# A change to a kernel

A Trainium2 kernel in raw Bass for eight cores. Each change is traced through the code before it is run; then its result is given, and at the end why.

## The inputs

From the reference program:

~~~python
D_MODEL = 1024
BATCH = 16
SEQ = 2048
DEPTH = 2
N_META = 16
BLOCK = 128
PAD_FRONT = BLOCK - N_META
ATT_HEADS = 8
ATT_KV_HEADS = 2
ATT_HEAD_DIM = 64
ATT_WIDTH = ATT_HEADS * ATT_HEAD_DIM
ATT_KV_WIDTH = ATT_KV_HEADS * ATT_HEAD_DIM
WINDOW = 128
N_BUCKETS = 32
MAX_EXACT = N_BUCKETS // 2
MAX_DISTANCE = 128
RET_HEADS = 4
RET_HEAD_DIM = 128
RET_WIDTH = RET_HEADS * RET_HEAD_DIM
ROT_BASE = 10000.0
CONV_WIDTH = 512
CONV_K = 3
N_BRANCH = 3
BRANCH_WIDTH = 512
SPLITS = (ATT_WIDTH, ATT_KV_WIDTH, ATT_KV_WIDTH, ATT_WIDTH,
          RET_WIDTH, RET_WIDTH, RET_WIDTH, RET_WIDTH,
          CONV_WIDTH, CONV_WIDTH, CONV_WIDTH, CONV_WIDTH,
          N_BRANCH * D_MODEL)
PROJ_WIDTH = 8448
RMS_EPS = 1e-6
GN_EPS = 1e-6
NEG_INF = -1e30
kernel_name = "hybrid_gated_swa_retention_shortconv"
def setup_inputs(seed: int = 0) -> dict:
    key = jax.random.key(seed)
    ks = jax.random.split(key, 10)
    f32 = jnp.float32
    x = jax.random.normal(ks[0], (BATCH, SEQ, D_MODEL), f32)
    meta_tokens = jax.random.normal(ks[1], (N_META, D_MODEL), f32)
    rel_bias = 0.1 * jax.random.normal(ks[2], (N_BUCKETS, ATT_HEADS), f32)
    norm_pre = 1.0 + 0.01 * jax.random.normal(ks[3], (DEPTH, D_MODEL), f32)
    w_in = jax.random.normal(ks[4], (DEPTH, D_MODEL, PROJ_WIDTH), f32) * (D_MODEL ** -0.5)
    conv_w = jax.random.normal(ks[5], (DEPTH, CONV_K, CONV_WIDTH), f32) * (CONV_K ** -0.5)
    attn_sinks = 0.5 * jax.random.normal(ks[6], (DEPTH, ATT_HEADS), f32)
    w_branch = jax.random.normal(ks[7], (DEPTH, N_BRANCH, BRANCH_WIDTH, D_MODEL), f32) * (BRANCH_WIDTH ** -0.5)
    w_out = jax.random.normal(ks[8], (DEPTH, D_MODEL, D_MODEL), f32) * (D_MODEL ** -0.5)
    norm_post = 1.0 + 0.01 * jax.random.normal(ks[9], (DEPTH, D_MODEL), f32)
    return {"x": x, "meta_tokens": meta_tokens, "rel_bias": rel_bias, "norm_pre": norm_pre,
            "w_in": w_in, "conv_w": conv_w, "attn_sinks": attn_sinks, "w_branch": w_branch,
            "w_out": w_out, "norm_post": norm_post}
~~~

## The kernel

This version passes the check below. Parts that the changes do not touch are left out, as marked.

~~~python
import math
from contextlib import ExitStack
import numpy as np
import concourse.bass as bass
import concourse.mybir as mybir
from concourse.bass_utils import run_bass_kernel_spmd
F32 = mybir.dt.float32
BF16 = mybir.dt.bfloat16
I32 = mybir.dt.int32
ALU = mybir.AluOpType
AF = mybir.ActivationFunctionType
AX = mybir.AxisListType
D = 1024
PW = 8448
NM = 16
NEG = -1.0e30
RMS_EPS = 1e-6
GN_EPS = 1e-6
N_CORES = 8
NB = 4
LG = [math.log1p(-(2.0 ** (-5.0 - h))) for h in range(4)]
G128 = [math.exp(128.0 * g) for g in LG]
GMETA = [math.exp((NM - 128.0) * g) for g in LG]
class Buf:
    __slots__ = ("name", "writers", "readers")
    def __init__(self, name=""):
        self.name = name
        self.writers = {}
        self.readers = {}
class DmaSem:
    def __init__(self, sem, group=False):
        self.sem = sem
        self.count = 0
        self.group = group
# ... lines 35 to 38 left out
    def __init__(self, t, b, sems=(), pool=None):
        self.t = t
        self.b = b
        self.sems = sems
        self.pool = pool
ENGS = ("pe", "act", "dve", "pool", "sp")
class Rec:
    def __init__(self):
        self.calls = []
    def matmul(self, *a, **k):
        self.calls.append(lambda e: e.matmul(*a, **k))
    def transpose(self, *a, **k):
        self.calls.append(lambda e: e.transpose(*a, **k))
    def activation(self, *a, **k):
        self.calls.append(lambda e: e.activation(*a, **k))
    def copy(self, *a, **k):
        self.calls.append(lambda e: e.copy(*a, **k))
    def tensor_copy(self, *a, **k):
        self.calls.append(lambda e: e.tensor_copy(*a, **k))
    def tensor_tensor(self, *a, **k):
        self.calls.append(lambda e: e.tensor_tensor(*a, **k))
    def tensor_scalar(self, *a, **k):
        self.calls.append(lambda e: e.tensor_scalar(*a, **k))
    def scalar_tensor_tensor(self, *a, **k):
        self.calls.append(lambda e: e.scalar_tensor_tensor(*a, **k))
    def tensor_single_scalar(self, *a, **k):
        self.calls.append(lambda e: e.tensor_single_scalar(*a, **k))
    def tensor_reduce(self, *a, **k):
        self.calls.append(lambda e: e.tensor_reduce(*a, **k))
    def bn_stats(self, *a, **k):
        self.calls.append(lambda e: e.bn_stats(*a, **k))
    def bn_aggr(self, *a, **k):
        self.calls.append(lambda e: e.bn_aggr(*a, **k))
    def memset(self, *a, **k):
        self.calls.append(lambda e: e.memset(*a, **k))
    def reciprocal(self, *a, **k):
        self.calls.append(lambda e: e.reciprocal(*a, **k))
    def dma_start(self, *a, **k):
        self.calls.append(lambda e: e.dma_start(*a, **k))
    def wait_ge(self, *a, **k):
        self.calls.append(lambda e: e.wait_ge(*a, **k))
    def play(self, e):
        for f in self.calls:
            ins = f(e)
        return ins
class Sched:
    def __init__(self):
        self.q = {e: [] for e in ENGS}
        self.seen = {e: {} for e in ENGS}
        self.ncomp = {e: 0 for e in ENGS}
    @staticmethod
    def deps(reads, writes):
        for b in reads:
            yield from b.writers.values()
        for b in writes:
            yield from b.writers.values()
            yield from b.readers.values()
    def add(self, eng, fn, reads=(), writes=(), dma=None, end=0.0):
        rec = Rec()
        fn(rec)
# ... lines 99 to 150 left out
            def body(e, ops=ops, eng=eng):
                for op in ops:
                    for d in op.waits:
                        if d.dma is not None:
                            e.wait_ge(d.dma.sem, d.dma.count if d.dma.group else d.order)
                        else:
                            e.wait_ge(sems[d.eng], d.sigval)
                    ins = op.fn(e)
                    if op.dma is not None:
                        ins.then_inc(op.dma.sem, 16)
                    elif op.signal:
                        ins.then_inc(sems[eng], 1)
# ... lines 163 to 165 left out
    def __init__(self, n=1):
        self.n = n
        self.wait = []
class Pool:
    def __init__(self, items, name):
        self.free = list(items)
        self.name = name
        self.wait = []
        for it in self.free:
            it.pool = self
class Alloc:
    __slots__ = ("pool",)
    def __init__(self, pool):
        self.pool = pool
class Req:
    __slots__ = ("alts", "reads", "writes", "pools", "dma", "slack", "nbytes")
    def __init__(self, alts, reads=(), writes=(), pools=(), dma=None, slack=None, nbytes=0):
        self.alts = alts
        self.reads = list(reads)
        self.writes = list(writes)
        self.pools = pools
        self.dma = dma
        self.slack = slack
        self.nbytes = nbytes
class Flow:
    __slots__ = ("gen", "prio", "head", "seq", "name")
    def __init__(self, gen, prio, seq, name):
        self.gen = gen
        self.prio = prio
        self.seq = seq
        self.name = name
        self.head = None
LAT = 0.12
PE_SLACK = 0.6
DMA_RATE = 240e3
DMA_LAT = 2.2
class Weaver:
    def __init__(self, S):
        self.S = S
        self.t = {e: 0.0 for e in ENGS}
        self.busy = {e: 0.0 for e in ENGS}
        self.bus = [0.0, 0.0]
        self.live = []
        self.n = 0
        self.gaps = {}
        self.open = {}
    def spawn(self, gen, prio, name=""):
        self.n += 1
        f = Flow(gen, prio, self.n, name)
        self.open[self.n] = name
        self.step(f, None)
    def hit(self, tok):
        tok.n -= 1
        if tok.n == 0:
            w, tok.wait = tok.wait, []
            for f in w:
                self.step(f, None)
    def put(self, *items):
        for it in items:
            p = it.pool
            if p.wait:
                f = p.wait.pop(0)
                self.step(f, it)
            else:
                p.free.append(it)
# ... lines 231 to 254 left out
    def avail(it):
        t = 0.0
        for d in it.b.writers.values():
            t = max(t, d.end)
        for d in it.b.readers.values():
            t = max(t, d.end)
        return t
    def pick(self, pool, k=0):
        return sorted(pool.free, key=self.avail)[k]
# ... lines 264 to 287 left out
    def run(self):
        while self.live:
# ... lines 290 to 323 left out
            w = r.writes + [it.b for it in got]
            self.S.add(eng, (lambda e, fn=fn, got=got: fn(e, *got)) if got else fn, r.reads, w, r.dma, end)
            self.step(f, got)
        if self.open:
            raise RuntimeError("flows left waiting: " + ", ".join(sorted(set(self.open.values()))))
def t_act(n, ptr=0):
    return 0.17 + n * 0.00082 + 0.08 * ptr
def t_dps(n):
    return (n + 150) / 960.0
def t_dsb(n):
    return (n + 110) / 960.0
def t_pool(n):
    return 0.1 + n * 0.0023
def t_mm(k, n):
    return k * max(0.098, n / 2230.0 + 0.003)
def t5_bucket_np(d):
    d = np.asarray(d)
    n = np.maximum(d, 0)
    nf = np.maximum(n, 1).astype(np.float32)
    large = 16 + (np.log(nf / np.float32(16)) / np.float32(math.log(128 / 16)) * np.float32(16)).astype(np.int32)
    large = np.minimum(large, 31)
    return np.where(n < 16, n, large)
def bucket_runs():
    bk = t5_bucket_np(np.arange(128))
    runs = []
    d = 16
    while d < 128:
        e = d
        while e + 1 < 128 and bk[e + 1] == bk[d]:
            e += 1
        runs.append((int(bk[d]), d, e))
        d = e + 1
    return runs
def host_consts(npos):
    half = 64
    lin = np.linspace(0.0, 1.0, half, dtype=np.float32)
    theta = (np.float32(1.0) / np.power(np.float32(10000.0), lin)).astype(np.float32)
    pos = np.arange(npos).astype(np.float32)
    ang = (pos[None, :] * theta[:, None]).astype(np.float32)
    cos = np.cos(ang).astype(np.float32)
    sin = np.sin(ang).astype(np.float32)
    rot = np.stack([np.concatenate([cos, cos], 0), np.concatenate([sin, -sin], 0)], axis=1)
    lg = np.array(LG)
    i = np.arange(128, dtype=np.float64)
    cf = np.zeros((128, 528), np.float32)
    jj = np.arange(128)[:, None]
    ii = np.arange(128)[None, :]
    for h in range(4):
        cf[:, h * 128:(h + 1) * 128] = (ii >= jj) / G128[h]
        cf[:, 512 + h] = np.exp(-i * lg[h]) * (128.0 ** -0.5)
        cf[:, 516 + h] = GN_EPS * np.exp(-2.0 * i * lg[h]) / (G128[h] ** 2)
    ident = np.eye(128, dtype=np.float32)
    return np.ascontiguousarray(rot, dtype=np.float32), cf, ident
W_TILES = [
    ("akv", [(512, 768)]), ("aq", [(0, 512)]), ("rk", [(1792, 2304)]), ("rq", [(1280, 1792)]),
    ("rv", [(2304, 2816)]), ("ag", [(768, 1280)]), ("rg", [(2816, 3328)]),
    ("cc", [(3840, 4352)]), ("cx", [(4352, 4864)]), ("cg", [(4864, 5376)]), ("cb", [(3328, 3840)]),
]
G_ORDER = (2, 0, 1)
for _d in range(8):
    W_TILES.append(("m%d" % _d, [(5376 + g * 1024 + _d * 128, 5376 + g * 1024 + (_d + 1) * 128) for g in G_ORDER]))
def tile_plan():
    plan = {}
    off = 0
    for nm, rs in W_TILES:
        n = sum(b - a for a, b in rs)
        plan[nm] = (8, n, off)
        off += 8 * 128 * n
    for q in range(4):
        plan["b%d" % q] = (12, 256, off)
        off += 12 * 128 * 256
    for h in range(2):
        plan["o%d" % h] = (8, 512, off)
        off += 8 * 128 * 512
    return plan, off
def pack_weights(w_in, w_branch, w_out):
# ... lines 400 to 402 left out
    for l in range(depth):
        for nm, rs in W_TILES:
            kc, n, off = plan[nm]
            t = np.concatenate([w_in[l][:, a:b] for a, b in rs], axis=1)
            out[l, off:off + 1024 * n] = t.reshape(8, 128, n).transpose(1, 0, 2).ravel()
        for q in range(4):
# ... lines 409 to 416 left out
def pack_conv(conv_w):
    w = np.asarray(conv_w, np.float32)
    return np.ascontiguousarray(w.reshape(w.shape[0], 3, 4, 128).transpose(3, 0, 1, 2).reshape(128, -1))
class Chunk:
    pass
def build_program(nseq=2, nblk=16, depth=2):
    nc = bass.Bass("TRN2", target_bir_lowering=False)
    S = Sched()
    W = Weaver(S)
    SL = nblk * 128
    nck = nblk // NB
    CW = NB * 128
    plan, total = tile_plan()
    def din(name, shape):
        return nc.dram_tensor(name, list(shape), F32, kind="ExternalInput").ap()
# ... lines 432 to 435 left out
    wp_h = nc.dram_tensor("w_packed", [depth, total], F32, kind="ExternalInput")
# ... lines 437 to 442 left out
    out_d = nc.dram_tensor("out", [nseq, SL, D], F32, kind="ExternalOutput").ap()
    wb_h = nc.dram_tensor("w_bf16", [depth, total], BF16)
    xs_d = nc.dram_tensor("xs", [max(depth - 1, 1), nseq, SL, D], F32).ap()
    xm_d = nc.dram_tensor("xm", [max(depth - 1, 1), NM, D], F32).ap()
    G_h = nc.dram_tensor("Gscr", [8, 128, 384], F32)
    es = ExitStack()
    with es:
        cnt = [0]
        def sb(shape, dt, name):
            cnt[0] += 1
            nm = "%s_%d" % (name, cnt[0])
            return TB(es.enter_context(nc.sbuf_tensor(nm, list(shape), dt)), Buf(nm))
        def sem(name):
            cnt[0] += 1
            return es.enter_context(nc.semaphore("%s_%d" % (name, cnt[0])))
        def dsem(name, group=False):
            return DmaSem(sem(name), group)
        def pool(n, shape, dt, name, nsem=0):
            items = [sb(shape, dt, name) for _ in range(n)]
            for it in items:
                it.sems = [dsem("d_" + name) for _ in range(nsem)]
            return Pool(items, name)
        sems = {e: sem("s_" + e) for e in ENGS}
        ps_items = []
        for k in range(8):
            ps_items.append(TB(es.enter_context(nc.psum_tensor("ps%d" % k, [128, 512], F32)), Buf("ps%d" % k)))
        PS = Pool(ps_items, "psum")
# ... lines 470 to 480 left out
        gsem = [dsem("d_g") for _ in range(2)]
        rot = sb([128, 2, CW], F32, "rot")
        rot_sem = dsem("d_rot")
        rotm = sb([128, 2, NM], F32, "rotm")
# ... lines 485 to 502 left out
        Y = sb([128, 512], F32, "Y")
# ... lines 504 to 511 left out
        f_p = pool(12, [128, 512], F32, "f")
# ... lines 513 to 607 left out
        def prev_of(c):
            if c.meta:
                return None
            return by_key[(c.l, c.s, c.k - 1)] if c.k > 0 else by_key[(c.l, None, -1)]
        def before(c):
            j = c.i - 1
            while j >= 0 and chunks[j].meta:
                j -= 1
            return chunks[j] if j >= 0 else None
        def dve(fn, n, reads, writes=(), pools=(), dur=None):
            return Req([("dve", fn, t_dps(n) if dur is None else dur)], reads, writes, pools)
        def act(fn, n, reads, writes=(), pools=(), ptr=0):
            return Req([("act", fn, t_act(n, ptr))], reads, writes, pools)
        def either(fa, fd, n, reads, writes=(), pools=(), nd=None):
            return Req([("act", fa, t_act(n)), ("dve", fd, t_dps(n if nd is None else nd))], reads, writes, pools)
        def copy_alts(out, in_, n, reads, writes, pools=()):
            return either(lambda e: e.copy(out=out, in_=in_), lambda e: e.tensor_copy(out=out, in_=in_), n, reads, writes, pools)
        def rsqrt(dst, src, tmp, rw):
# ... lines 626 to 645 left out
        def w_tok(grp, nm):
            return w_box.setdefault((grp, nm), [Tok(), None])
# ... lines 648 to 692 left out
        def w_take(gi, nm):
            box = w_tok(gi, nm)
            yield box[0]
            kc, n, off = plan[nm]
            slot = box[1]
            return slot, slot.t[:, 0:kc * n].rearrange("p (a b) -> p a b", a=kc)
        def load_x(c, b, it, s_):
            r = c.T
            if c.l == 0:
                src = meta_d if c.meta else x_d[c.s, (c.k * NB + b) * 128:(c.k * NB + b + 1) * 128, :]
                rd = []
            else:
                src = xm_d[c.l - 1] if c.meta else xs_d[c.l - 1, c.s, (c.k * NB + b) * 128:(c.k * NB + b + 1) * 128, :]
                pc = by_key[(c.l - 1, c.s, c.k)]
                rd = [pc.stored[b]]
            return Req([("sp", lambda e: e.dma_start(out=it.t[0:r, :], in_=src), 0.0)], rd, [it.b], dma=s_, nbytes=r * 4096)
        def norm_flow():
            lay = -1
            for c in chunks:
                if c.l != lay:
                    lay = c.l
                    yield Req([("sp", lambda e, l=lay: e.dma_start(out=gpre.t[:], in_=npre_d[l:l + 1, :].broadcast_to([128, D])), 0.0)],
                              [], [gpre.b], dma=gsem[0], nbytes=1 << 19)
                    yield dve(lambda e: e.tensor_scalar(out=gpre.t[:], in0=gpre.t[:], scalar1=32.0, scalar2=None, op0=ALU.mult),
                              1024, [gpre.b], [gpre.b])
                c.hT = yield Alloc(hTm_p if c.meta else hT_p)
                r = c.T
                for b0 in range(0, c.nb, 2):
# ... lines 721 to 732 left out
                    for j in range(nbb):
                        hh = yield Alloc(h_p)
                        hs.append(hh)
                        yield act(lambda e, j=j, hh=hh: e.activation(out=hh.t[0:r, :], in_=xs[j].t[0:r, :], func=AF.Square,
                                                                   accum_out=st.t[0:r, j:j + 1]),
                                  1250, [xs[j].b], [hh.b, st.b])
                    yield dve(lambda e: e.tensor_scalar(out=st.t[0:r, 2:2 + nbb], in0=st.t[0:r, 0:nbb], scalar1=1024.0 * RMS_EPS,
                                                        scalar2=None, op0=ALU.add), 2, [st.b], [st.b], dur=0.16)
                    yield from rsqrt(st.t[0:r, 4:4 + nbb], st.t[0:r, 2:2 + nbb], tmp, [st.b])
                    for j in range(nbb):
                        hh = hs[j]
                        yield dve(lambda e, j=j, hh=hh: e.scalar_tensor_tensor(
                            out=hh.t[0:r, :], in0=xs[j].t[0:r, :], scalar=st.t[0:r, 4 + j:5 + j], in1=gpre.t[0:r, :],
                            op0=ALU.mult, op1=ALU.mult), 1100, [xs[j].b, st.b, gpre.b], [hh.b])
                        W.put(xs[j])
                        W.spawn(norm_out(c, bs[j], hh), 2, "norm_out")
                    W.put(st, tmp)
        def norm_out(c, b, hh):
            r = c.T
            def fn(e, ps):
                v = ps.t.bitcast(BF16)
                for k in range(8):
                    ins = e.transpose(out=v[:, k * r:(k + 1) * r], in_=hh.t[0:r, k * 128:(k + 1) * 128],
                                      identity=ident.t[0:r, 0:r])
                return ins
            (ps,) = yield Req([("pe", fn, t_mm(8, 128))], [hh.b, ident.b], pools=(PS,))
            W.put(hh)
            src = ps.t.bitcast(BF16)[:, 0:8 * r].rearrange("p (a b) -> p a b", a=8)
            yield copy_alts(c.hT.t[:, :, b * 128:b * 128 + r], src, 8 * r, [ps.b], [c.hT.b])
            W.put(ps)
            W.hit(c.hT_ok)
        def proj(c, slot, wv, col):
            def fn(e, ps):
                for k in range(8):
                    ins = e.matmul(ps.t[:, 0:c.W], lhsT=wv[:, k, col:col + 128], rhs=c.hT.t[:, k, 0:c.W],
                                   start=(k == 0), stop=(k == 7))
                return ins
            return Req([("pe", fn, t_mm(8, c.W))], [slot.b, c.hT.b], pools=(PS,), slack=0.15)
        def proj_tok(c, slot, wv, b, c0, n, o0, ps):
            r = c.T
            def fn(e):
                for k in range(8):
                    ins = e.matmul(ps.t[0:r, o0:o0 + n], lhsT=c.hT.t[:, k, b * 128:b * 128 + r], rhs=wv[:, k, c0:c0 + n],
                                   start=(k == 0), stop=(k == 7))
                return ins
            return fn
        def ev_q(c, ct, ps):
            yield act(lambda e: e.activation(out=c.qT.t[:, ct, 0:c.W], in_=ps.t[:, 0:c.W], func=AF.Copy, scale=0.125),
                      c.W, [ps.b], [c.qT.b])
            W.put(ps)
            W.hit(c.q_ok)
        def ev_k(c, ps):
            yield c.carried
            dst = kTm if c.meta else kT
            o = 0 if c.meta else 128
            n = c.W
            yield copy_alts(dst.t[:, 0, o:o + n], ps.t[:, 0:n], n, [ps.b], [dst.b])
            W.hit(c.kv_ok)
            yield copy_alts(dst.t[64:128, 1, o:o + n], ps.t[0:64, 0:n], n, [ps.b], [dst.b])
            W.hit(c.kv_ok)
            yield copy_alts(dst.t[0:64, 1, o:o + n], ps.t[64:128, 0:n], n, [ps.b], [dst.b])
            W.hit(c.kv_ok)
            W.put(ps)
        def ev_v(c, ps):
            yield c.carried
            r = c.T
            dst = Vxm if c.meta else Vx
            o = 0 if c.meta else 1
            yield act(lambda e: e.copy(out=dst.t[0:r, o:o + c.nb, :, 0:64],
                                       in_=ps.t[0:r, 0:c.nb * 128].rearrange("p (a b c) -> p a b c", a=c.nb, b=2)),
                      c.nb * 128, [ps.b], [dst.b])
            W.put(ps)
            W.hit(c.kv_ok)
        def carry(c):
            pc = prev_of(c)
            bc = before(c)
            if bc is not None:
                yield bc.S_done
                yield bc.PV_done
            yield pc.kv_ok
            if pc.meta:
                yield Req([("pool", lambda e: e.tensor_copy(out=kT.t[:, :, 128 - NM:128], in_=kTm.t[:]), 0.2)], [kTm.b], [kT.b])
                yield Req([("pool", lambda e: e.tensor_copy(out=Vx.t[0:NM, 0, :, :], in_=Vxm.t[:, 0, :, :]), 0.3)], [Vxm.b], [Vx.b])
            else:
                yield Req([("pool", lambda e: e.tensor_copy(out=kT.t[:, :, 0:128], in_=kT.t[:, :, CW:CW + 128]), 0.4)], [kT.b], [kT.b])
                yield Req([("pool", lambda e: e.tensor_copy(out=Vx.t[:, 0, :, :], in_=Vx.t[:, NB, :, :]), 0.3)], [Vx.b], [Vx.b])
            W.hit(c.carried)
            W.hit(c.kv_ok)
        def ev_rot(c, h, ps, dst, tok):
            tb = rotm if c.meta else rot
            n = c.W
            yield c.rot_ok
            (A,) = yield dve(lambda e, A: e.tensor_tensor(out=A.t[:, 0:n], in0=ps.t[:, 0:n], in1=tb.t[:, 0, 0:n], op=ALU.mult),
                             n, [ps.b, tb.b], pools=(f_p,))
            (B,) = yield dve(lambda e, B: e.tensor_tensor(out=B.t[64:128, 0:n], in0=ps.t[0:64, 0:n], in1=tb.t[0:64, 1, 0:n], op=ALU.mult),
                             n, [ps.b, tb.b], pools=(f_p,))
            yield dve(lambda e: e.tensor_tensor(out=B.t[0:64, 0:n], in0=ps.t[64:128, 0:n], in1=tb.t[64:128, 1, 0:n], op=ALU.mult),
                      n, [ps.b, tb.b], [B.b])
            W.put(ps)
            W.hit(c.rot_done)
            yield Req([("pool", lambda e: e.tensor_tensor(out=dst.t[:, h, 0:n], in0=A.t[:, 0:n], in1=B.t[:, 0:n], op=ALU.add),
                        t_pool(n))], [A.b, B.b], [dst.b])
            W.put(A, B)
            W.hit(tok)
        def ev_rv(c, b, ps):
            r = c.T
            yield dve(lambda e: e.tensor_tensor(out=c.V.t[0:r, b, :].rearrange("p (h c) -> p h c", h=4),
                                                in0=ps.t[0:r, :].rearrange("p (h c) -> p h c", h=4),
                                                in1=gk_tok[0:r].unsqueeze(2).broadcast_to([r, 4, 128]), op=ALU.mult),
                      512, [ps.b, cf.b], [c.V.b])
            W.put(ps)
            W.hit(c.rv_ok)
        def ev_gate(c, ct, ps, dst, tok):
            n = c.W
            (t,) = yield act(lambda e, t: e.activation(out=t.t[:, 0:n], in_=ps.t[:, 0:n], func=AF.Tanh, scale=0.5), n,
                             [ps.b], pools=(f_p,))
            yield dve(lambda e: e.scalar_tensor_tensor(out=dst.t[:, ct, 0:n], in0=t.t[:, 0:n], scalar=1.0, in1=ps.t[:, 0:n],
                                                       op0=ALU.add, op1=ALU.mult), n, [t.b, ps.b], [dst.b])
            W.put(ps, t)
            W.hit(tok)
        def ev_cc(c, ct, ps):
            n = c.W
            (t,) = yield act(lambda e, t: e.copy(out=t.t[:, 0:n], in_=ps.t[:, 0:n]), n, [ps.b], pools=(cc_p,))
            W.put(ps)
            c.ccs[ct] = t
            W.hit(c.cc_ok[ct])
        def ev_cx(c, ct, ps):
            n = c.W
            uu = um if c.meta else u
            yield c.cc_ok[ct]
            yield c.halo_ok
            t = c.ccs[ct]
            yield dve(lambda e: e.tensor_tensor(out=uu.t[:, ct, 2:2 + n], in0=ps.t[:, 0:n], in1=t.t[:, 0:n], op=ALU.mult), n,
                      [ps.b, t.b], [uu.b])
            W.put(ps, t)
# ... lines 868 to 871 left out
            (t0,) = yield Req([("pool", lambda e, t0: e.tensor_scalar(out=t0.t[:, 0:n], in0=uu.t[:, ct, 0:n], scalar1=wc[:, 0, :],
                                                                  scalar2=None, op0=ALU.mult), t_pool(n) * 0.6)],
                              [uu.b, wcv.b], pools=(f_p,))
            yield dve(lambda e: e.scalar_tensor_tensor(out=t0.t[:, 0:n], in0=uu.t[:, ct, 1:1 + n], scalar=wc[:, 1, :],
                                                       in1=t0.t[:, 0:n], op0=ALU.mult, op1=ALU.add), n, [uu.b, t0.b, wcv.b], [t0.b])
            yield dve(lambda e: e.scalar_tensor_tensor(out=t0.t[:, 0:n], in0=uu.t[:, ct, 2:2 + n], scalar=wc[:, 2, :],
                                                       in1=t0.t[:, 0:n], op0=ALU.mult, op1=ALU.add), n, [uu.b, t0.b, wcv.b], [t0.b])
            W.hit(c.u_done)
            yield c.gc_ok[ct]
            yield Req([("pool", lambda e: e.tensor_tensor(out=c.cga.t[:, ct, 0:n], in0=t0.t[:, 0:n], in1=c.cga.t[:, ct, 0:n], op=ALU.mult),
                        t_pool(n))], [t0.b, c.cga.b], [c.cga.b])
            W.put(t0)
            W.hit(c.br_ok[2])
# ... lines 885 to 898 left out
        def ev_cb(c, ct, ps):
            n = c.W
            yield c.cg_ok
            yield dve(lambda e: e.tensor_tensor(out=c.cga.t[:, ct, 0:n], in0=ps.t[:, 0:n], in1=c.cga.t[:, ct, 0:n], op=ALU.mult), n,
                      [ps.b, c.cga.b], [c.cga.b])
            W.put(ps)
            W.hit(c.gc_ok[ct])
        def ev_tm(c, d, g, ps):
            n = c.W
            (t,) = yield act(lambda e, t: e.activation(out=t.t[:, 0:n], in_=ps.t[:, 0:n], func=AF.Tanh, scale=0.5), n,
                             [ps.b], pools=(tm_p,))
            W.put(ps)
            c.tm[(d, g)] = t
            W.hit(c.tm_ok[(d, g)])
        def load_rot(c):
            bc = before(c)
            if c.meta:
                W.hit(c.rot_ok)
                return
            if bc is not None:
                yield bc.rot_done
            p0 = NM + c.k * CW
            yield Req([("sp", lambda e: e.dma_start(out=rot.t[:], in_=rot_d[:, :, p0:p0 + CW]), 0.0)], [], [rot.b], dma=rot_sem,
                      nbytes=1 << 19)
            W.hit(c.rot_ok)
# ... lines 924 to 1048 left out
            def fn(e, ps):
                v = ps.t.bitcast(BF16)
                for k in range(4):
                    ins = e.transpose(out=v[:, k * r:(k + 1) * r], in_=ya.t[0:r, k * 128:(k + 1) * 128], identity=ident.t[0:r, 0:r])
                return ins
# ... lines 1054 to 1060 left out
        def attn_half(c, b, g, ya, done):
# ... lines 1062 to 1073 left out
            p = yield Alloc(p_p)
            def fn(e, s0, s1):
                sc = (s0, s1)
                for cc in range(2):
                    for hh in range(2):
                        p0 = hh * 64
                        sl = g if hh == 0 else 1 - g
                        ins = e.matmul(sc[hh].t[0:r, cc * 256:cc * 256 + nk],
                                       lhsT=c.qT.t[p0:p0 + 64, 2 * g + cc, b * 128:b * 128 + r],
                                       rhs=kv.t[p0:p0 + 64, sl, k0:k0 + nk], start=True, stop=True)
                return ins
# ... lines 1085 to 1113 left out
            def fnt(e, ps):
                v = ps.t.bitcast(BF16)
                for j in range(4):
                    for i, (o, n, _, _) in enumerate(kbs):
                        q = 2 * j + i
                        ins = e.transpose(out=v[0:n, q * 128:q * 128 + r], in_=p.t[0:r, j, o:o + n], identity=ident.t[0:r, 0:r])
                return ins
# ... lines 1121 to 1131 left out
            def fnv(e, ps):
                for j in range(4):
                    for i, (o, n, vt, vs) in enumerate(kbs):
                        ins = e.matmul(ps.t[0:r, j * 65:(j + 1) * 65], lhsT=pT.t[0:n, 2 * j + i, 0:r], rhs=vt.t[0:n, vs, g, :],
                                       start=(i == 0), stop=(i == len(kbs) - 1))
                return ins
# ... lines 1138 to 1144 left out
            yield dve(lambda e: e.tensor_tensor(out=ya.t[0:r, g * 256:(g + 1) * 256].rearrange("p (g c) -> p g c", g=4),
                                                in0=ov[:, :, 0:64],
                                                in1=st.t[0:r, 16:20].unsqueeze(2).broadcast_to([r, 4, 64]), op=ALU.mult),
                      256, [ps.b, st.b], [ya.b])
            W.put(ps, st)
            W.hit(done)
        def ret_free(c):
            c.ret_n -= 1
            if c.ret_n == 0:
                W.put(c.krT, *([] if c.meta else [c.V]))
                if c.full:
                    W.put(c.qrT)
        def ret_state(c):
# ... lines 1158 to 1168 left out
            for b in range(c.nb):
# ... lines 1170 to 1173 left out
                def fn(e, ps, b=b):
                    v = ps.t.bitcast(BF16)
                    for h in range(4):
                        ins = e.transpose(out=v[0:r, h * 128:(h + 1) * 128], in_=c.krT.t[:, h, b * 128:b * 128 + r], identity=ident.t[:])
                    return ins
                (ps,) = yield Req([("pe", fn, t_mm(4, 128))], [c.krT.b, ident.b], pools=(PS,))
                kt = yield Alloc(kt_p)
                yield copy_alts(kt.t[0:r, :], ps.t.bitcast(BF16)[0:r, 0:512], 512, [ps.b], [kt.b])
                W.put(ps)
                def fn2(e, ps, b=b):
                    for h in range(4):
                        sl = slice(h * 128, (h + 1) * 128)
                        ins = e.matmul(ps.t[:, sl], lhsT=kt.t[0:r, sl], rhs=c.V.t[0:r, b, sl], start=True, stop=True)
                    return ins
# ... lines 1188 to 1190 left out
                if c.meta:
                    for h in range(4):
                        sl = slice(h * 128, (h + 1) * 128)
                        yield dve(lambda e, h=h, sl=sl: e.tensor_scalar(out=Ym.t[:, sl], in0=ps.t[:, sl], scalar1=GMETA[h], scalar2=None,
                                                                        op0=ALU.mult), 128, [ps.b], [Ym.b])
                    W.put(ps)
                    yield act(lambda e: e.copy(out=Ybm.t[:], in_=Ym.t[:]), 512, [Ym.b], [Ybm.b])
                    continue
                src = Ym if (c.k == 0 and b == 0) else Y
                for h in range(4):
                    sl = slice(h * 128, (h + 1) * 128)
                    yield dve(lambda e, h=h, sl=sl, src=src: e.scalar_tensor_tensor(
                        out=Y.t[:, sl], in0=src.t[:, sl], scalar=G128[h], in1=ps.t[:, sl], op0=ALU.mult, op1=ALU.add),
                        128, [ps.b, src.b], [Y.b])
                W.put(ps)
                (yb,) = yield act(lambda e, yb: e.copy(out=yb.t[:], in_=Y.t[:]), 512, [Y.b], pools=(Yb_p,))
                c.Yb[b + 1] = yb
                W.hit(c.Yb_ok[b + 1])
            W.hit(c.Y_done)
        def ret_out(c):
# ... lines 1211 to 1213 left out
            st = yield Alloc(sm_p)
            mv = yield Alloc(sm_p)
            fin = Tok(c.nb)
            osb = {}
# ... lines 1218 to 1223 left out
            yield dve(lambda e: e.tensor_tensor(
                out=mv.t[0:r, 0:n].rearrange("p (a b) -> p a b", b=4), in0=var.rearrange("p (a b) c -> p a (b c)", b=4),
                in1=epsT[0:r].unsqueeze(1).broadcast_to([r, c.nb, 4]), op=ALU.add), n, [st.b, cf.b], [mv.b], dur=0.18)
            tmp = yield Alloc(sm_p)
            yield from rsqrt(mv.t[0:r, 16:16 + n], mv.t[0:r, 0:n], tmp, [mv.b])
            W.put(tmp)
            left = Tok(c.nb)
            for b in range(c.nb):
                W.spawn(ret_fin(c, b, osb[b], st, mv, left), 0, "ret_fin")
            yield left
            W.put(st, mv)
        def ret_block(c, b, st, osb, fin):
            r = c.T
            def fn(e, ps):
                for h in range(4):
                    ins = e.matmul(ps.t[0:r, h * 128:h * 128 + r], lhsT=c.krT.t[:, h, b * 128:b * 128 + r],
                                   rhs=c.qrT.t[:, h, b * 128:b * 128 + r], start=True, stop=True)
                return ins
# ... lines 1242 to 1245 left out
            yield dve(lambda e: e.tensor_tensor(out=iv, in0=pv, in1=maskT[0:r].rearrange("p (h c) -> p h c", h=4)[:, :, 0:r],
                                                op=ALU.mult), 512, [ps.b, cf.b], [iT.b])
            W.put(ps)
            cross = not c.meta
            yb = None
            if cross:
                yield c.Yb_ok[b]
                yb = c.Yb[b]
            def fn2(e, ps):
                for h in range(4):
                    sl = slice(h * 128, (h + 1) * 128)
                    ins = e.matmul(ps.t[0:r, sl], lhsT=iT.t[0:r, h * 128:h * 128 + r], rhs=c.V.t[0:r, b, sl], start=True, stop=not cross)
                    if cross:
                        ins = e.matmul(ps.t[0:r, sl], lhsT=c.qrT.t[:, h, b * 128:b * 128 + r], rhs=yb.t[:, sl], start=False, stop=True)
                return ins
            (ps,) = yield Req([("pe", fn2, t_mm(8, 128))], [iT.b, c.V.b, c.qrT.b] + ([yb.b] if cross else []), pools=(PS,))
            W.put(iT)
            if cross and yb is not Ybm:
                W.put(yb)
            ret_free(c)
            (o,) = yield act(lambda e, o: e.copy(out=o.t[0:r, :], in_=ps.t[0:r, :]), 512, [ps.b], pools=(f_p,))
            W.put(ps)
            osb[b] = o
            bn = yield Alloc(sm_p)
            for h in range(4):
                yield dve(lambda e, h=h: e.bn_stats(out=bn.t[0:r, h * 6:(h + 1) * 6], in_=o.t[0:r, h * 128:(h + 1) * 128]), 128,
                          [o.b], [bn.b])
            for h in range(4):
                k = (b * 4 + h) * 2
                yield dve(lambda e, h=h, k=k: e.bn_aggr(out=st.t[0:r, k:k + 2], in_=bn.t[0:r, h * 6:(h + 1) * 6]), 6,
                          [bn.b], [st.b], dur=0.18)
            W.put(bn)
            W.hit(fin)
        def ret_fin(c, b, o, st, mv, left):
            r = c.T
            yr = yield Alloc(y_p)
            for h in range(4):
                k = b * 4 + h
                yield dve(lambda e, h=h, k=k: e.tensor_scalar(
                    out=yr.t[0:r, h * 128:(h + 1) * 128], in0=o.t[0:r, h * 128:(h + 1) * 128],
                    scalar1=st.t[0:r, 2 * k:2 * k + 1], scalar2=mv.t[0:r, 16 + k:17 + k], op0=ALU.subtract, op1=ALU.mult),
                    64, [o.b, st.b, mv.b], [yr.b])
            W.put(o)
            W.hit(left)
            yield c.rg_ok
            def fn(e, ps):
                v = ps.t.bitcast(BF16)
                for k in range(4):
                    ins = e.transpose(out=v[:, k * r:(k + 1) * r], in_=yr.t[0:r, k * 128:(k + 1) * 128], identity=ident.t[0:r, 0:r])
                return ins
            (ps,) = yield Req([("pe", fn, t_mm(4, 128))], [yr.b, ident.b], pools=(PS,))
            W.put(yr)
            src = ps.t.bitcast(BF16)[:, 0:4 * r].rearrange("p (a b) -> p a b", a=4)
            dst = c.srg.t[:, :, b * 128:b * 128 + r]
            yield dve(lambda e: e.tensor_tensor(out=dst, in0=src, in1=dst, op=ALU.mult), 4 * r, [ps.b, c.srg.b], [c.srg.b])
            W.put(ps)
            W.hit(c.br_ok[1])
        def mix(c, d, g, ps, pg, ok):
            n = c.W
            tm = c.tm[(d, g)]
            (x,) = yield dve(lambda e, x: e.scalar_tensor_tensor(out=x.t[:, 0:n], in0=tm.t[:, 0:n], scalar=1.0, in1=ps.t[:, 0:n],
                                                                 op0=ALU.add, op1=ALU.mult), n, [tm.b, ps.b], pools=(f_p,))
            W.put(ps, tm)
            pg[g] = x
            W.hit(ok)
        def mix_sum(c, d, pg, ok2, ok3):
            n = c.W
            a, b, e_ = G_ORDER
            yield ok2
            yield Req([("pool", lambda e: e.tensor_tensor(out=pg[a].t[:, 0:n], in0=pg[a].t[:, 0:n], in1=pg[b].t[:, 0:n], op=ALU.add),
                        t_pool(n))], [pg[a].b, pg[b].b], [pg[a].b])
            W.put(pg[b])
            yield ok3
            dst = c.mx[d // 4].t[:, d % 4, 0:n]
            yield Req([("pool", lambda e: e.tensor_tensor(out=dst, in0=pg[a].t[:, 0:n], in1=pg[e_].t[:, 0:n], op=ALU.add),
                        t_pool(n))], [pg[a].b, pg[e_].b], [c.mx[d // 4].b])
            W.put(pg[a], pg[e_])
            W.hit(c.mx_ok)
        def load_gpost():
            for l in range(depth):
                if l:
                    yield gp_free[l - 1]
                yield Req([("sp", lambda e: e.dma_start(out=gpost.t[:], in_=npost_d[l:l + 1, :].broadcast_to([128, D])), 0.0)],
                          [], [gpost.b], dma=gsem[1], nbytes=1 << 19)
                yield dve(lambda e: e.tensor_scalar(out=gpost.t[:], in0=gpost.t[:], scalar1=32.0, scalar2=None, op0=ALU.mult),
                          1024, [gpost.b], [gpost.b])
                W.hit(gp_ok[l])
# ... lines 1333 to 1351 left out
                                def fn(e, ps, c=c, g=g, br=br, dd=dd, wv=wv):
                                    for k in range(4):
                                        ins = e.matmul(ps.t[:, 0:c.W], lhsT=wv[:, 4 * g + k, dd * 128:(dd + 1) * 128],
                                                       rhs=br.t[:, k, 0:c.W], start=(k == 0), stop=(k == 3))
                                    return ins
# ... lines 1357 to 1374 left out
                                def fn(e, ps, c=c, b=b, wv=wv):
                                    for k in range(8):
                                        ins = e.matmul(ps.t[0:c.T, :], lhsT=c.mx[k // 4].t[:, k % 4, b * 128:b * 128 + c.T],
                                                       rhs=wv[:, k, :], start=(k == 0), stop=(k == 7))
                                    return ins
# ... lines 1380 to 1384 left out
        def mix_both(c, d, g, ps, pg, ok2, ok3, i):
            yield from mix(c, d, g, ps, pg, ok3)
            if i < 2:
                W.hit(ok2)
        def out_ev(c, ps, sq, j, half, zs, ev):
            r = c.T
            (z,) = yield copy_alts_f(ps, r)
            zs[(j, half)] = z
            yield act(lambda e: e.activation(out=ps.t[0:r, :], in_=ps.t[0:r, :], func=AF.Square,
                                             accum_out=sq.t[0:r, 2 * j + half:2 * j + half + 1]), 740, [ps.b], [ps.b, sq.b])
            W.put(ps)
            W.hit(ev)
        def copy_alts_f(ps, r):
            return Req([("act", lambda e, z: e.copy(out=z.t[0:r, :], in_=ps.t[0:r, :]), t_act(512)),
                        ("dve", lambda e, z: e.tensor_copy(out=z.t[0:r, :], in_=ps.t[0:r, :]), t_dps(512))], [ps.b], [], (f_p,))
        def out_fin(c, bs, sq, zs, ev):
            r = c.T
# ... lines 1402 to 1404 left out
            yield dve(lambda e: e.scalar_tensor_tensor(out=sq.t[0:r, 4:4 + nbb].unsqueeze(2), in0=sv[:, :, 0:1],
                                                       scalar=16.0 * 1024.0 * RMS_EPS, in1=sv[:, :, 1:2], op0=ALU.add, op1=ALU.add),
                      4, [sq.b], [sq.b], dur=0.16)
            tmp = yield Alloc(sm_p)
# ... lines 1409 to 1411 left out
            for j, b in enumerate(bs):
                xr = yield Alloc(x_p)
                yield load_x(c, b, xr, xr.sems[0])
                for half in range(2):
                    z = zs[(j, half)]
                    hs = slice(half * 512, (half + 1) * 512)
                    yield dve(lambda e, z=z, j=j, hs=hs: e.scalar_tensor_tensor(
                        out=z.t[0:r, :], in0=z.t[0:r, :], scalar=sq.t[0:r, 8 + j:9 + j], in1=gpost.t[0:r, hs],
                        op0=ALU.mult, op1=ALU.mult), 512, [z.b, sq.b, gpost.b], [z.b])
                    yield Req([("pool", lambda e, z=z, hs=hs, xr=xr: e.tensor_tensor(out=xr.t[0:r, hs], in0=z.t[0:r, :], in1=xr.t[0:r, hs],
                                                                              op=ALU.add), t_pool(512)),
                               ("dve", lambda e, z=z, hs=hs, xr=xr: e.tensor_tensor(out=xr.t[0:r, hs], in0=z.t[0:r, :], in1=xr.t[0:r, hs],
                                                                             op=ALU.add), t_dsb(512) + 0.4)], [z.b, xr.b], [xr.b])
# ... lines 1425 to 1451 left out
        LAST[0] = W
        S.add("sp", lambda e: e.wait_ge(sems["sp"], 0), reads=out_bs)
        SBUF_LEFT[0] = nc.sbuf_bytes_remaining
        with nc.allow_non_contiguous_dma(reason="small constant loads"):
# ... lines 1456 to 1458 left out
_CACHE = {}
SBUF_LEFT = [0]
LAST = [None]
def _get_program(key):
    if key not in _CACHE:
        _CACHE[key] = build_program(*key)
    return _CACHE[key]
def kernel(x, meta_tokens, rel_bias, norm_pre, w_in, conv_w, attn_sinks, w_branch, w_out, norm_post):
    x = np.ascontiguousarray(np.asarray(x, dtype=np.float32))
    B, SL, _ = x.shape
# ... lines 1469 to 1471 left out
    rot, cf, ident = host_consts(NM + SL)
# ... lines 1473 to 1490 left out
~~~

## The check

Each version is built for the chip and then run in the instruction-level simulator with its race detector on. The run must end, and the outputs must be finite and agree with the reference within bounds. A version can fail by a data race, a semaphore race, a deadlock, NaN or inf, wrong values, a read of memory that it has not written, or a refusal by the build. The simulator fills memory that was never written with NaN and refuses most reads of bytes that still belong to an earlier tile.

## Change 1, to the kernel above

~~~diff
--- before.py
+++ after.py
@@ -362,7 +362,7 @@
     ang = (pos[None, :] * theta[:, None]).astype(np.float32)
     cos = np.cos(ang).astype(np.float32)
     sin = np.sin(ang).astype(np.float32)
-    rot = np.stack([np.concatenate([cos, cos], 0), np.concatenate([sin, -sin], 0)], axis=1)
+    rot = np.stack([np.concatenate([cos, cos], 0), np.concatenate([-sin, sin], 0)], axis=1)
     lg = np.array(LG)
     i = np.arange(128, dtype=np.float64)
     cf = np.zeros((128, 528), np.float32)
@@ -786,11 +786,11 @@
             dst = kTm if c.meta else kT
             o = 0 if c.meta else 128
             n = c.W
-            yield copy_alts(dst.t[:, 0, o:o + n], ps.t[:, 0:n], n, [ps.b], [dst.b])
+            yield copy_alts(dst.t[:, 0, o:o + n], ps.t[:, 0:n], n, [ps.b], [dst.b, ps.b])
             W.hit(c.kv_ok)
-            yield copy_alts(dst.t[64:128, 1, o:o + n], ps.t[0:64, 0:n], n, [ps.b], [dst.b])
+            yield copy_alts(dst.t[64:128, 1, o:o + n], ps.t[0:64, 0:n], n, [ps.b], [dst.b, ps.b])
             W.hit(c.kv_ok)
-            yield copy_alts(dst.t[0:64, 1, o:o + n], ps.t[64:128, 0:n], n, [ps.b], [dst.b])
+            yield copy_alts(dst.t[0:64, 1, o:o + n], ps.t[64:128, 0:n], n, [ps.b], [dst.b, ps.b])
             W.hit(c.kv_ok)
             W.put(ps)
         def ev_v(c, ps):
@@ -818,20 +818,26 @@
                 yield Req([("pool", lambda e: e.tensor_copy(out=Vx.t[:, 0, :, :], in_=Vx.t[:, NB, :, :]), 0.3)], [Vx.b], [Vx.b])
             W.hit(c.carried)
             W.hit(c.kv_ok)
+        def copy_alts_p(d0, s0, ps, n):
+            return act(lambda e, B: e.copy(out=B.t[d0:d0 + 64, 0:n], in_=ps.t[s0:s0 + 64, 0:n]), n, [ps.b], [], (f_p,))
+        def copy_alts_q(B, d0, s0, ps, n):
+            return act(lambda e: e.copy(out=B.t[d0:d0 + 64, 0:n], in_=ps.t[s0:s0 + 64, 0:n]), n, [ps.b], [B.b])
         def ev_rot(c, h, ps, dst, tok):
             tb = rotm if c.meta else rot
             n = c.W
             yield c.rot_ok
+            (B,) = yield copy_alts_p(64, 0, ps, n)
+            yield copy_alts_q(B, 0, 64, ps, n)
             (A,) = yield dve(lambda e, A: e.tensor_tensor(out=A.t[:, 0:n], in0=ps.t[:, 0:n], in1=tb.t[:, 0, 0:n], op=ALU.mult),
-                             n, [ps.b, tb.b], pools=(f_p,))
-            (B,) = yield dve(lambda e, B: e.tensor_tensor(out=B.t[64:128, 0:n], in0=ps.t[0:64, 0:n], in1=tb.t[0:64, 1, 0:n], op=ALU.mult),
-                             n, [ps.b, tb.b], pools=(f_p,))
-            yield dve(lambda e: e.tensor_tensor(out=B.t[0:64, 0:n], in0=ps.t[64:128, 0:n], in1=tb.t[64:128, 1, 0:n], op=ALU.mult),
-                      n, [ps.b, tb.b], [B.b])
+                             n, [ps.b, tb.b], [ps.b], pools=(f_p,))
             W.put(ps)
+            yield Req([("pool", lambda e: e.tensor_tensor(out=B.t[:, 0:n], in0=B.t[:, 0:n], in1=tb.t[:, 1, 0:n], op=ALU.mult),
+                        t_pool(n))], [B.b, tb.b], [B.b])
             W.hit(c.rot_done)
             yield Req([("pool", lambda e: e.tensor_tensor(out=dst.t[:, h, 0:n], in0=A.t[:, 0:n], in1=B.t[:, 0:n], op=ALU.add),
-                        t_pool(n))], [A.b, B.b], [dst.b])
+                        t_pool(n)),
+                       ("dve", lambda e: e.tensor_tensor(out=dst.t[:, h, 0:n], in0=A.t[:, 0:n], in1=B.t[:, 0:n], op=ALU.add),
+                        t_dsb(n) + 0.9)], [A.b, B.b], [dst.b])
             W.put(A, B)
             W.hit(tok)
         def ev_rv(c, b, ps):
@@ -1281,10 +1287,11 @@
             yr = yield Alloc(y_p)
             for h in range(4):
                 k = b * 4 + h
-                yield dve(lambda e, h=h, k=k: e.tensor_scalar(
-                    out=yr.t[0:r, h * 128:(h + 1) * 128], in0=o.t[0:r, h * 128:(h + 1) * 128],
-                    scalar1=st.t[0:r, 2 * k:2 * k + 1], scalar2=mv.t[0:r, 16 + k:17 + k], op0=ALU.subtract, op1=ALU.mult),
-                    64, [o.b, st.b, mv.b], [yr.b])
+                def gn(e):
+                    e.tensor_scalar(out=yr.t[0:r, h * 128:(h + 1) * 128], in0=o.t[0:r, h * 128:(h + 1) * 128],
+                                    scalar1=st.t[0:r, 2 * k:2 * k + 1], scalar2=mv.t[0:r, 16 + k:17 + k],
+                                    op0=ALU.subtract, op1=ALU.mult)
+                yield Req([("pool", gn, 0.5), ("dve", gn, 0.4 + 0.4)], [o.b, st.b, mv.b], [yr.b])
             W.put(o)
             W.hit(left)
             yield c.rg_ok
~~~

### Trace

1. The diff, hunk by hunk.
- `host_consts`: plane 1 of `rot` goes from `[sin, -sin]` to `[-sin, sin]` over 128 partitions; it is read through `rot` and `rotm`.
- `ev_k`: the three copies out of the PSUM bank now list `ps.b` among their writes. Addresses are unchanged.
- New helpers `copy_alts_p` and `copy_alts_q`: ScalarE copies of 64 partitions from `ps` into an `f_p` tile `B` (fp32, [128, 512]) with a partition shift.
- `ev_rot`: two ScalarE copies fill `B`; the VectorE product `A` declares `ps.b` as a write; GpSimd multiplies `B` by the sine plane in place; `W.hit(c.rot_done)` follows that; the final add gains a VectorE alternative.
- `ret_fin`: the normalisation becomes a closure `gn`, offered to GpSimd or VectorE, over `o`, `st`, `mv`, `yr`.

2. Does the sign swap match the new data path? Let x1 be PSUM partitions 0:64 and x2 be 64:128. Before: `B[64:128] = ps[0:64] * tb[0:64, 1]` = x1·sin, and `B[0:64] = ps[64:128] * tb[64:128, 1]` = −x2·sin. After: `copy_alts_p(64, 0, ...)` puts x1 in `B[64:128]`, `copy_alts_q(B, 0, 64, ...)` puts x2 in `B[0:64]`. The product with `tb.t[:, 1, 0:n]` then gives `B[0:64]` = x2·(−sin) and `B[64:128]` = x1·sin. Both halves equal the old values. The copies are fp32 to fp32, so the product sees the same numbers. The load of `rotm` is left out; the printed `rot` load slices only positions, `rot_d[:, :, p0:p0 + CW]`.

3. Is all of `B` written before the GpSimd read? For an ordinary chunk n = 512, the two copies cover partitions 64:128 and 0:64, columns 0:512; for a meta chunk `tb` is `rotm` of width `NM` = 16 and all three instructions use the same `0:n`. The first copy gets `B` into its writes by `w = r.writes + [it.b for it in got]`; the second declares `[B.b]`. The product declares `[B.b, tb.b]` as reads, so `deps` yields the ScalarE writers. Columns beyond n are never read.

4. Are the new operands legal? ScalarE reads PSUM from partition 0 or 64 and writes fp32 SBUF at 64 or 0; the Trainium skill page "PSUM — Partial Sum Buffer" allows ScalarE reads of any dtype, and both ranges come from dim 0 and start on a quadrant. The GpSimd product touches `B` and `tb`, both SBUF, both starting at partition 0. In `gn`, `o` is an `f_p` tile filled by the ScalarE copy out of PSUM, `st` and `mv` come from `sm_p`, `yr` from `y_p`; none is one of the `PS` items, so GpSimd has no PSUM operand. Both pointer scalars are columns of `sm_p` tiles and share a dtype. The VectorE add has `A` and `B` starting at partition 0, the same quadrant.

5. Can two engines meet in the bank in `ev_rot`? The same PSUM page states that two engines on one bank and quadrant collide, read against read included. Order of accessors: TensorE writes; ScalarE reads partitions 0:64; ScalarE reads 64:128; VectorE reads 0:128. The VectorE request has writes `[ps.b]`, and `deps` yields `b.readers.values()` for a written buffer, which holds the ScalarE reader. The two ScalarE reads are one engine. `W.put(ps)` comes after the VectorE request, so the next matmul into that bank depends on it as a writer. The argument order also fits: `dve(fn, n, reads, writes, pools=...)` receives `[ps.b]` as writes. The collision is closed by that `[ps.b]`.

6. `ev_k`: copy 1 reads all partitions, copy 2 reads 0:64, copy 3 reads 64:128, each on ScalarE or VectorE. Each now writes `ps.b` in the bookkeeping, which only adds edges to earlier requests; an edge to an already recorded request cannot form a cycle.

7. Can `rot` be overwritten under its readers? Readers per head are now VectorE (plane 0) and GpSimd (plane 1), both declaring `tb.b`. `load_rot` of the next chunk does `yield bc.rot_done` and then a DMA with writes `[rot.b]`. The hit sits after the GpSimd request, so when the last head hits, every reader is recorded, and the DMA depends on the readers. With one hit per `ev_rot` call, as before, the token count is unchanged. Had the hit stayed above the product this would be open; the line order `W.put(ps)`, product, `W.hit(c.rot_done)` shuts it.

8. GpSimd product then GpSimd add on `B`. The Trainium skill page "GPSIMD Engine Reference" warns that consecutive instructions are no barrier between cores. Here partition p of `B` is written and read by the same core, and `B.b` is declared as written by the first and read by the second. How `add` turns same-engine edges into waits is left out.

9. Does the closure `gn` bind the right h and k? It has no default arguments. The generator is suspended at the `yield` while the request is live. `run` calls `self.S.add(...)` and only afterwards `self.step(f, got)`; `add` runs `fn(rec)` at once, and `Rec.tensor_scalar` receives its arguments already evaluated. For b = 0: h = 0 gives k = 0, columns 0:128, `st[0:1]`, `mv[16:17]`; h = 2 gives k = 2, columns 256:384, `st[4:5]`, `mv[18:19]`. For b = 3, h = 3: k = 15, columns 384:512, `st[30:31]`, `mv[31:32]`. These match the old lambda. `gn` returns nothing, but `play` returns the `ins` of its recorded call, which carries `then_inc`. The four writes to `yr` may split over two engines; each declares `[yr.b]`, and the transposes read `yr.b`. `W.put(o)` and `W.hit(left)` follow all four requests.

10. Can `f_p` starve? Each `ev_rot` still takes two tiles, but now `B` first and `A` two requests later while holding `ps`; before, `A` then `B` in consecutive requests. With eight banks, at most eight such flows hold one tile of twelve while wanting a second. Other holders (`osb`, `zs`, `pg`, `t0`) keep tiles across tokens, and the selection in `run` is left out, so exhaustion of the pool cannot be counted from the printed lines. No tile or semaphore is added, so SBUF use stays the same.

11. Weighing. No fault is certain: the values in `B` are unchanged, the closure is evaluated before the loop advances, and no GpSimd operand lies in PSUM. The riskiest new access is the VectorE read of `ps` after the ScalarE reads of the same bank, closed by `[ps.b, tb.b], [ps.b], pools=(f_p,)`. A stall over `f_p` under the new schedule remains merely possible. The version should pass.

Verdict before the run: it passes the check (chance of passing: 85 in 100).

### Result

The version passed the check. It also gave the right result on a Trainium2 chip.

## Why change 1 passed

A near version failed with a data race:

~~~text
PsumBankConflict: PSUM bank conflict (core 0): Activation READ(ps0) and the earlier DVE READ(ps0) both use PSUM bank 0, partitions 0-31, and nothing orders them: the earlier instruction is DVE instruction #89 and engine Activation is only synchronized with DVE instructions through #87.
Prior Instruction I-26130 : DVE TensorTensor out=[dt.float32@f_114_set:[[512, 128], [1, 16]]] in=[dt.float32@ps0_set:[[512, 128], [1, 16]], dt.float32@rotm_18_set:[[32, 128], [1, 16]]] op=AluOpType.mult  update:S[s_dve_3]++1
Current Instruction I-20357 : ACT TensorCopy out=[dt.float32@f_113_set+32768:[[512, 64], [1, 16]]] in=[dt.float32@ps0_set:[[512, 64], [1, 16]]]  update:S[s_act_2]++1
~~~

From that version to this one:

~~~diff
--- before.py
+++ after.py
@@ -787,9 +787,9 @@
             o = 0 if c.meta else 128
             n = c.W
-            yield copy_alts(dst.t[:, 0, o:o + n], ps.t[:, 0:n], n, [ps.b], [dst.b])
+            yield copy_alts(dst.t[:, 0, o:o + n], ps.t[:, 0:n], n, [ps.b], [dst.b, ps.b])
             W.hit(c.kv_ok)
-            yield copy_alts(dst.t[64:128, 1, o:o + n], ps.t[0:64, 0:n], n, [ps.b], [dst.b])
+            yield copy_alts(dst.t[64:128, 1, o:o + n], ps.t[0:64, 0:n], n, [ps.b], [dst.b, ps.b])
             W.hit(c.kv_ok)
-            yield copy_alts(dst.t[0:64, 1, o:o + n], ps.t[64:128, 0:n], n, [ps.b], [dst.b])
+            yield copy_alts(dst.t[0:64, 1, o:o + n], ps.t[64:128, 0:n], n, [ps.b], [dst.b, ps.b])
             W.hit(c.kv_ok)
             W.put(ps)
@@ -830,5 +830,5 @@
             yield copy_alts_q(B, 0, 64, ps, n)
             (A,) = yield dve(lambda e, A: e.tensor_tensor(out=A.t[:, 0:n], in0=ps.t[:, 0:n], in1=tb.t[:, 0, 0:n], op=ALU.mult),
-                             n, [ps.b, tb.b], pools=(f_p,))
+                             n, [ps.b, tb.b], [ps.b], pools=(f_p,))
             W.put(ps)
             yield Req([("pool", lambda e: e.tensor_tensor(out=B.t[:, 0:n], in0=B.t[:, 0:n], in1=tb.t[:, 1, 0:n], op=ALU.mult),
~~~

The change gives the bank in `ev_rot` readers on two engines: the ScalarE copies `copy_alts_p` and `copy_alts_q`, and the VectorE product into `A`. The Trainium skill page "PSUM — Partial Sum Buffer" states that two engines on one bank and quadrant collide, read against read included, and the near version's message applies the same rule. `deps` orders a reader only behind `b.writers`, so two requests that merely read `ps.b` get no edge.

The message names that pair. I-26130 is the product, reading `ps0` over 128 partitions with `rotm`, 16 columns, so a meta chunk. I-20357 reads 64 partitions of `ps0` from its start and writes `f_113` at +32768 = 64 × 512, partition 64: `copy_alts_p(64, 0, ps, n)`. They overlap from partition 0.

The line `n, [ps.b, tb.b], [ps.b], pools=(f_p,))` declares the product a writer of `ps.b`, so `deps` yields `b.readers.values()` and VectorE waits for the ScalarE copies. In the kernel before the change all three reads of the bank were VectorE instructions, so no second reading engine was present. The `ev_k` edits are not named in the message; no run is shown with the `ev_rot` edit but without them.

The trace in hindsight. The forecast was right, and step 5 decided it: it named the ScalarE and VectorE reads of one bank and closed them by the `[ps.b]` write, the edit whose absence produced the near version's conflict. Step 10's doubt about `f_p` is settled: the run ended in the simulator and on the chip. Step 2 rested on the left-out load of `rotm`, step 8 on the left-out handling of same-engine edges in `add`, step 10 on the left-out selection in `run`; the correct outputs agree with all three. Step 5 also assumed that `add` keeps the ScalarE reader in `b.readers`, which is left out; the pass bears it out.

To carry over. When a change moves one of several reads of one PSUM bank and quadrant to another engine, check that an edge orders the two readers, since read against read collides there and a tracker that orders reads only behind writers adds none. Declaring the later reader a writer of the bank supplied that edge here.
